# A change to a kernel

A Trainium2 kernel in raw Bass. Each change is traced through the code before it is run; then its result is given, and at the end why.

## The inputs

From the reference program:

~~~python
D_MODEL = 1024
BATCH = 1
SEQ = 256
DEPTH = 2
DEC_BATCH = 1
DEC_SEQ = 1024
PAST_LEN = 512
GRID_W = 64
HEAD_DIM = 64
NA_HEADS = 4
NA_KH = 8
NA_KW = 16
DIFF_HEADS = 4
DIFF_QK_DIM = 32
DIFF_V_DIM = 2 * DIFF_QK_DIM
FNET_GROUPS = 4
FNET_GROUP_DIM = 64
SWA_HEADS = 4
SWA_KV_HEADS = 2
SWA_WINDOW = 128
D_FF = 4 * D_MODEL
Q_BLOCK = 128
ROPE_BASE = 10000.0
NORM_EPS = 1e-6
NEG_INF = -1e30
NA_WIDTH = NA_HEADS * HEAD_DIM
DIFF_QK_WIDTH = DIFF_HEADS * 2 * DIFF_QK_DIM
DIFF_WIDTH = DIFF_HEADS * DIFF_V_DIM
FNET_WIDTH = FNET_GROUPS * FNET_GROUP_DIM
SWA_WIDTH = SWA_HEADS * HEAD_DIM
SWA_KV_WIDTH = SWA_KV_HEADS * HEAD_DIM
MIX_WIDTH = NA_WIDTH + DIFF_WIDTH + FNET_WIDTH + SWA_WIDTH
IN_WIDTH = 3 * NA_WIDTH + 2 * DIFF_QK_WIDTH + DIFF_WIDTH + FNET_WIDTH + SWA_WIDTH + 2 * SWA_KV_WIDTH
kernel_name = 'hybrid_diffusion_prefix_trunk_step'
~~~

The reference program's inputs, by name, type and shape:

~~~text
x_prompt: float32 [1, 256, 1024]
x_sample: float32 [1, 1024, 1024]
cache_na_k: float32 [1, 2, 512, 4, 64]
cache_na_v: float32 [1, 2, 512, 4, 64]
cache_diff_k: float32 [1, 2, 512, 4, 64]
cache_diff_v: float32 [1, 2, 512, 4, 64]
cache_swa_k: float32 [1, 2, 512, 2, 64]
cache_swa_v: float32 [1, 2, 512, 2, 64]
c: float32 [1, 1024]
c_ctx: float32 [1024]
w_ada: float32 [2, 1024, 6144]
b_ada: float32 [2, 6144]
norm1_g: float32 [2, 1024]
norm2_g: float32 [2, 1024]
w_in: float32 [2, 1024, 2304]
na_rpb: float32 [2, 4, 15, 31]
diff_lq1: float32 [2, 32]
diff_lk1: float32 [2, 32]
diff_lq2: float32 [2, 32]
diff_lk2: float32 [2, 32]
diff_subln_g: float32 [2, 64]
w_fourier: float32 [2, 256, 256]
swa_sink: float32 [2, 4]
w_out: float32 [2, 1024, 1024]
w_mlp1: float32 [2, 1024, 4096]
w_mlp2: float32 [2, 4096, 1024]
final_g: float32 [1024]
~~~

## The kernel

This version passes the check below. Parts that the changes do not touch are left out, as marked.

~~~python
import math
from contextlib import ExitStack
import numpy as np
import concourse.bass as bass
from concourse import mybir
F32 = mybir.dt.float32
F32R = mybir.dt.float32r
ALU = mybir.AluOpType
ACT = mybir.ActivationFunctionType
AX = mybir.AxisListType
P = 128
D = 1024
KT = D // P
SEQ, LAT, PAST, DEPTH = 256, 1024, 512, 2
TOK = LAT + SEQ
KEYS = LAT + PAST + SEQ
GRID_W, NA_KH, NA_KW = 64, 8, 16
ROWS = LAT // GRID_W
HD = 64
W_IN = 2304
D_FF = 4096
EPS = 1e-6
NEG = -1e30
ROPE_BASE = 10000.0
CHUNKS = [(0, 512), (512, 512), (1024, 256)]
NCH = len(CHUNKS)
UW = 256
FS = float(32) ** -0.5
QS = float(HD) ** -0.5
NU_IN, NU_OUT, NB = W_IN // UW, D // UW, D_FF // UW
U_LAYER = NU_IN + NU_OUT + 2 * NB
IN_UNITS = [("t", "A", "q"), ("t", "A", "k"), ("n", "na_v", 0), ("t", "B", "q"), ("t", "B", "k"), ("n", "df_v", 256),
            ("n", "fc", 512), ("t", "D", "q"), ("s", "D", "k")]
CREDIT = 2
def row_window(r):
    return min(max(r - NA_KH // 2, 0), ROWS - NA_KH)
def key_tile0(t):
    return min(max(t - 2, 0), ROWS // 2 - 5)
def constants():
    c = {}
    eye = np.eye(P, dtype=np.float32)
    i = np.arange(P)
    c["ident"] = eye
    c["ones"] = np.ones((P, KEYS), np.float32)
    c["headsum"] = (i[:, None] // HD == i[None, :] // HD).astype(np.float32)
    c["swap"] = np.stack([(i[:, None] == (i[None, :] ^ 8)), (i[:, None] == (i[None, :] ^ 16))]).astype(np.float32)
    ang = 2.0 * np.pi * np.outer(np.arange(HD), np.arange(HD)) / HD
    blk = np.kron(np.eye(2), np.cos(ang)), np.kron(np.eye(2), -np.sin(ang))
    c["dft_ch"] = np.stack(blk).astype(np.float32)
    for name, n in (("lat", LAT), ("ctx", SEQ)):
        a = 2.0 * np.pi * (np.outer(np.arange(n), np.arange(n)) % n) / n
        c["dft_" + name] = np.stack([np.cos(a), np.sin(a)]).astype(np.float32) / np.float32(math.sqrt(n * HD))
    rope = np.zeros((2, 2, P, LAT), np.float32)
    t = np.arange(LAT)
    for kind, d in enumerate((32, HD)):
        n = d // 2
        half = n // 2
        inv = np.float32(ROPE_BASE) ** (-np.arange(half, dtype=np.float32) / np.float32(half))
        for r in range(P):
            j = r % d
            pos = (t // GRID_W) if j < n else (t % GRID_W)
            a = pos.astype(np.float32) * inv[j % half]
            rope[kind, 0, r] = np.cos(a)
            rope[kind, 1, r] = np.sin(a) * (-1.0 if j % n < half else 1.0)
    c["rope"] = rope
    col = np.arange(GRID_W)
    cstart = np.clip(col - NA_KW // 2, 0, GRID_W - NA_KW)
    cmask = (col[None, :] >= cstart[:, None]) & (col[None, :] < cstart[:, None] + NA_KW)
    m = np.where(cmask, 0.0, NEG).astype(np.float32)
    c["na_mask"] = np.concatenate([np.tile(m, (1, 23)), np.tile(m.T, (1, 23))])
    q, k = i[:, None], i[None, :]
    prev, nxt = np.where(k >= q, 0.0, NEG), np.where(k <= q, 0.0, NEG)
    c["swa_mask_q"] = np.concatenate([prev, np.zeros((P, P)), nxt], 1).astype(np.float32)
    c["swa_mask_k"] = np.concatenate([nxt.T, np.zeros((P, P)), prev.T], 1).astype(np.float32)
    sel = np.zeros((2, P, P), np.float32)
    sel[0, 64, 64:] = 1.0
    sel[1, 64, :64] = 1.0
    c["sink_rows"] = sel
    c["lam_init"] = np.array([0.8 - 0.6 * math.exp(-0.3 * l) for l in range(DEPTH)], np.float32)
    c["pair"] = np.array([[1, 0], [0, 1], [1, 1]], np.float32)
    return c
CONST = constants()
def na_pattern(t):
    return {0: 0, 1: 1, 6: 3, 7: 4}.get(t, 2)
def attention_jobs():
    jobs, v = [], 0
    for kind, heads in (("B", [(h, s) for h in range(4) for s in range(2)]), ("A", [(h, 0) for h in range(4)]),
                        ("D", [(h, 0) for h in range(4)])):
        for h, s in heads:
            for c in range(NCH):
                jobs.append((kind, h, s, c, v))
            v += 1
    return jobs
# ... lines 94 to 109 left out
def key_steps(kind, c):
    if c == 2:
        return [(LAT + PAST + P * k, 0, SEQ, None) for k in range(2)]
    out = [(LAT + P * k, 0, 512, None) for k in range(PAST // P)]
    for kt in range(LAT // P):
        if kind == "B":
            out.append((kt * P, 0, 512, None))
            continue
        if kind == "A":
            ts = [t for t in range(4) if key_tile0(4 * c + t) <= kt < key_tile0(4 * c + t) + 5]
        else:
            ts = [t for t in range(4) if abs(4 * c + t - kt) <= 1]
        if ts:
            q0, n = ts[0] * P, len(ts) * P
            tab = (kt - 2 * c) * 512 + q0 if kind == "A" else (4 * c + ts[0] - kt + 1) * P
            out.append((kt * P, q0, n, tab))
    return out
JOBS = attention_jobs()
NJ = len(JOBS)
def n_pieces(j):
    return len(row_pieces(JOBS[j][0], JOBS[j][3]))
def n_steps(j):
    return len(key_steps(JOBS[j][0], JOBS[j][3]))
# ... lines 133 to 145 left out
SLOTS = attention_slots()
PIECES = sum(n_pieces(j) for j in range(NJ))
STEPS = sum(n_steps(j) for j in range(NJ))
# ... lines 149 to 153 left out
        gs.append(dict(form="cache", kind=kind, row=rows, unit=-1, col=LAT, n=PAST, dst=("k", kind, rows)))
# ... lines 155 to 168 left out
GROUPS = in_groups()
# ... lines 170 to 185 left out
NG, NT, NR, NN = len(GROUPS), _t, _r, _n
_h = 0
for _i, _g in enumerate(GROUPS):
    for _x in ([_g] if _g["form"] in ("t", "cache") else []) + ([GROUPS[_i - 1]] if _i and GROUPS[_i - 1]["form"] == "rope" else []):
        _x["hi"] = _h
        _h += 1
assert _h == NT and GROUPS[-1]["form"] != "rope"
def n_stores(g):
    n = 1 if g["nform"] != "t" else 0
    if g["t"] >= LAT // P:
        n += 2 if g["nform"] == "s" else (g["unit"] in (1, 2, 4, 5))
    return n
_b = [0, 0]
for _g in GROUPS:
    if _g["form"] == "n":
        _g["stored_before"] = _b[_g["ni"] % 2]
        _b[_g["ni"] % 2] += 16 * n_stores(_g)
N_BYTES = _b
NDFT = 2 * (LAT // P) + SEQ // P
DFT_USES = [len(range(s, NDFT, 4)) for s in range(4)]
def bias_parts(which):
    out = []
    if which == 0:
        for pi, t in enumerate((0, 1, 2, 6, 7)):
            for a in range(2):
                r = 2 * t + a
                w = row_window(r)
                out.append((a, pi * 640 + (w - 2 * key_tile0(t)) * 64, w - r + 11, NA_KH))
        return out
    r0 = 8 * (which - 1)
    for k in range(6):
        for b in range(2):
            rk = 2 * (2 * (which - 1) + k) + b
            rs = [r for r in range(r0, r0 + 8) if row_window(r) <= rk < row_window(r) + NA_KH]
            if rs:
                out.append((b, k * 512 + (rs[0] - r0) * 64, 11 - rk + rs[0], len(rs)))
    return out
BIAS_PARTS = [bias_parts(w) for w in range(3)]
ADDS = [(j, i) for j in range(NJ) for i, s in enumerate(key_steps(JOBS[j][0], JOBS[j][3])) if s[3] is not None]
ADD_INDEX = {ji: n for n, ji in enumerate(ADDS)}
NADD = len(ADDS)
ADD0 = [sum(1 for a in ADDS if a[0] < j) for j in range(NJ + 1)]
HEAD_DMAS = [{"B": 7, "A": 6, "D": 6}[JOBS[v * NCH][0]] + (3 if JOBS[v * NCH][2] == 0 else 0) for v in range(16)]
HEAD_IN = [16 * sum(HEAD_DMAS[u] for u in range(v + 1) if u % 2 == v % 2) for v in range(16)]
HEAD_ALL = [HEAD_IN[14], HEAD_IN[15]]
NV = NJ // NCH
PAIRS = [v for v in range(NV) if JOBS[v * NCH][0] != "B" and JOBS[v * NCH][1] % 2 == 1]
NAO = (len(PAIRS) + 2) * NCH
RECIP_AT, SCALE_AT, PAIR_AT = (0, 5), (1, 1), [(1, 3), (1, 5), (1, 7)]
T_USES = [sum(1 for i in range(NT) if i % 2 == b) for b in range(2)]
N_USES = [sum(1 for i in range(NN) if i % 2 == b) for b in range(2)]
R_USES = [sum(1 for i in range(NR) if i % 2 == b) for b in range(2)]
Q_LAYER = NU_OUT * NCH * 2 + NB * NCH * KT
M_LAYER = NB * NCH * 2
NORMS = 2 * DEPTH + 1
FT = KT * NCH
PHASES = 4
def trunk(nc, I, O):
    ctx = ExitStack()
    ctx.enter_context(nc.allow_non_contiguous_dma(reason="small vectors are laid over the partitions"))
    def sem(name):
        return ctx.enter_context(nc.semaphore(name))
# ... lines 248 to 251 left out
    W0 = H0 + 2 * KT * TOK * 4
    C0 = W0 + 3 * 16384 + 8192
    cur = {"c": C0}
    def at(name, shape, dt, off):
        size = 4 * int(np.prod(shape[1:]))
        assert off + size <= top, (name, off + size, top)
        return nc.alloc_sbuf_tensor_at(name, shape, dt, offset=off).ap(), off + size
    def put(name, shape, dt=F32):
        ap, cur["c"] = at(name, shape, dt, cur["c"])
        cur["c"] = -(-cur["c"] // 32) * 32
        return ap
    xT, _ = at("xT", [P, KT, TOK], F32, X0)
    h_hi, _ = at("h_hi", [P, KT, TOK], F32R, H0)
    h_lo, _ = at("h_lo", [P, KT, TOK], F32R, H0 + KT * TOK * 4)
# ... lines 266 to 268 left out
        b, _ = at(f"w_lo{s}", [P, 2048], F32R, o)
        w_hi.append(a)
        w_lo.append(b)
    stage, _ = at("stage", [P, 2048], F32, W0 + 3 * 16384)
# ... lines 273 to 290 left out
    TMP = cur["c"]
    def tmp(start=None):
        cur["c"] = TMP if start is None else start
    tmp()
# ... lines 295 to 317 left out
    off = H0
    for s in range(4):
        a, off = at(f"ada_w{s}", [P, KT, 512], F32, off)
        ada_w.append(a)
    m_row, _ = at("m_row", [3, 4, 512], F32, off)
    x_nat, _ = at("x_nat", [P, TOK // P, D], F32, W0)
    off = H0
    fc_n, off = at("fc_n", [P, TOK // P, 256], F32, off)
    dft_t = []
    for s in range(4):
        a, off = at(f"dft_t{s}", [P, 2, 512], F32, off)
        dft_t.append(a)
    f_ab, off = at("f_ab", [P, 4, 512], F32, off)
    w_f, off = at("w_f", [P, 2, 256], F32, off)
    dft_ch, off = at("dft_ch", [P, 2, P], F32, off)
    g_cs, off = at("g_cs", [P, 2, 2, 256], F32, off)
    off = H0
# ... lines 335 to 340 left out
    NP_RING = 8
    prob = []
    for s in range(NP_RING):
        a, off = at(f"prob{s}", [P, 512], F32, off)
        prob.append(a)
    assert off <= W0
    off = W0
    na_q, off = at("na_q", [P, 5 * 640], F32, off)
    na_k = []
    for c in range(2):
        a, off = at(f"na_k{c}", [P, 6 * 512], F32, off)
        na_k.append(a)
    o_b, off = at("o_b", [P, 2, TOK], F32, off)
    o_ad, off = at("o_ad", [P, TOK], F32, off)
    sb = []
    for s in range(2):
        a, off = at(f"sb{s}", [P, 512], F32, off)
        sb.append(a)
    assert off <= C0
    cur["c"] = TMP
    swa_q, swa_k = put("swa_q", [P, 384]), put("swa_k", [P, 384])
    sink_rows = put("sink_rows", [P, 2, P])
    mp = put("mp", [P, 4, 4])
    mcol = [put(f"mcol{i}", [P, 4]) for i in range(2)]
    junk = put("junk", [P, 2, 384])
    o_raw = [put(f"o_raw{i}", [P, TOK]) for i in range(2)]
    rden = put("rden", [P, TOK])
    den_c, den_r = put("den_c", [P, TOK // P]), put("den_r", [P, TOK // P])
    p_sink = put("p_sink", [P, 512])
    ao_hi = [put(f"ao_hi{i}", [P, 512], F32R) for i in range(NCH)]
    ao_lo = [put(f"ao_lo{i}", [P, 512], F32R) for i in range(NCH)]
    y_nat, _ = at("y_nat", [P, TOK // P, D], F32, W0)
    pad_zero, _ = at("pad_zero", [4, 23 * 127], F32, W0 + 40960)
    cur["c"] = TMP
    toe_m = put("toe_m", [P, 23 * 64])
    toe_t = [put(f"toe_t{i}", [P, 23 * 64]) for i in range(2)]
    bank = ctx.enter_context(nc.psum_tensor("bank", [P, 8, 512], F32))
    def scratch(name, shape):
        return nc.dram_tensor(name, shape, F32).ap()
    s_q = {k: scratch(f"s_q{k}", [2, 256, TOK]) for k in "ABD"}
    s_k = {k: scratch(f"s_k{k}", [2, 256 if k != "D" else P, KEYS]) for k in "ABD"}
    s_v = scratch("s_v", [TOK, 1024])
    s_o = scratch("s_o", [2, D, TOK])
    s_den, s_rden = scratch("s_den", [16, TOK]), scratch("s_rden", [16, TOK])
    s_mods = scratch("s_mods", [DEPTH, P, 96])
    PADR, PADC = 23, 127
    s_pad = scratch("s_pad", [DEPTH, 4, 2, PADR, PADC])
    s_ones = scratch("s_ones", [1, KEYS])
    s_toe = scratch("s_toe", [DEPTH, 4, 2, 64, PADR * 64])
    toe_in, toe_add = sem("toe_in"), sem("toe_add")
    toe_ld, toe_st = [sem(f"toe_ld{i}") for i in range(2)], [sem(f"toe_st{i}") for i in range(2)]
    phase, ones_in = sem("phase"), sem("ones_in")
    ada_ok, seen = sem("ada_ok"), sem("seen")
    const_in, pad_in = sem("const_in"), sem("pad_in")
    misc = sem("misc")
    xin = sem("xin")
    cond_rdy, cond_e, cond_d = sem("cond_rdy"), sem("cond_e"), sem("cond_d")
    ada_in = [sem(f"ada_in{i}") for i in range(4)]
    ada_rows, ada_copied, ada_used, ada_modp, ada_mods, ada_saved = (sem("ada_rows"), sem("ada_copied"), sem("ada_used"),
                                                          sem("ada_modp"), sem("ada_mods"), sem("ada_saved"))
    xt_full, xt_free = sem("xt_full"), sem("xt_free")
    small_in, small_rdy, mod_rdy = sem("small_in"), sem("small_rdy"), sem("mod_rdy")
    stage_full, whi_rdy, wlo_rdy, w_used = sem("stage_full"), sem("whi_rdy"), sem("wlo_rdy"), sem("w_used")
    n_sq, n_squ, n_std, n_rs, n_t, n_f, n_hi, n_lo = (sem("n_sq"), sem("n_squ"), sem("n_std"), sem("n_rs"), sem("n_t"),
                                                      sem("n_f"), sem("n_hi"), sem("n_lo"))
    z_full = sem("z_full")
    zf_rdy, rp_full, rp_1, rp_2, zr_rdy, zhi_rdy, zlo_rdy = (sem("zf_rdy"), sem("rp_full"), sem("rp_1"), sem("rp_2"),
                                                             sem("zr_rdy"), sem("zhi_rdy"), sem("zlo_rdy"))
    z_out = [sem(f"z_out{i}") for i in range(2)]
    vn_rdy = sem("vn_rdy")
# ... lines 411 to 436 left out
    def settle(e):
        e.sem_inc(seen, 1)
    def barrier(e, k):
        settle(e)
        e.drain().then_inc(phase, 1)
        e.wait_ge(phase, 5 * k)
        settle(e)
    SLOT_OUT = [0, 2, 1, 2]
    def unit_slot(n):
        if n < NU_IN:
            return n % 3
        if n < NU_IN + NU_OUT:
            return SLOT_OUT[n - NU_IN]
        b, down = divmod(n - NU_IN - NU_OUT, 2)
        return 2 if down else b % 2
    def unit_prev(n):
        if n < NU_IN:
            return n - 3 if n >= 3 else None
        if n < NU_IN + NU_OUT:
            return NU_IN + 1 if n == NU_IN + 3 else None
        return n - 2 if (n - NU_IN - NU_OUT) % 2 else n - 4
    def hi_unit(pool, l, n, slot, prev):
        pool.wait_ge(stage_full, (l * U_LAYER + n + 1) * 16)
        if prev is not None:
            pool.wait_ge(w_used, l * U_LAYER + prev + 1 + 1)
        settle(pool)
        pool.tensor_scalar(w_hi[slot], stage, 1.0, 0.0, ALU.mult, ALU.add).then_inc(whi_rdy, 1)
    def lo_unit(dve, l, n, slot):
        dve.wait_ge(whi_rdy, l * U_LAYER + n + 1)
        dve.tensor_tensor(w_lo[slot], stage, w_hi[slot].bitcast(F32), ALU.subtract).then_inc(wlo_rdy, 1)
    def load_unit(sp, l, n, src):
        sp.wait_ge(wlo_rdy, l * U_LAYER + n + 1)
        sp.dma_start(stage.rearrange("p (k n) -> p k n", k=src.shape[1]), src).then_inc(stage_full, 16)
# ... lines 470 to 473 left out
    w_ada_v = I["w_ada"].rearrange("l (k p) n -> l p k n", p=P)
    def norm_act(act, nn, x_at, final=None):
        def squares(c):
            c0, n = CHUNKS[c]
            x_at(act, c)
            for k in range(KT):
                i = (nn * NCH + c) * KT + k
                act.wait_ge(n_squ, i + 1)
                act.activation(sq[k % 2][:, :n], xT[:, k, c0:c0 + n], ACT.Square).then_inc(n_sq, 1)
            act.wait_ge(n_squ, (nn * NCH + c + 1) * KT + CREDIT)
            act.wait_ge(n_rs, nn * NCH + c + 1 + 1)
            act.activation(std[:, :n], bank[:, 6 + c % 2, :n], ACT.Sqrt, bias=eps_c, scale=1.0 / D).then_inc(n_std, 1)
        def upper(c):
            c0, n = CHUNKS[c]
            for k in range(KT):
                i = (nn * NCH + c) * KT + k
                act.wait_ge(n_f, i + 1 + CREDIT)
                act.activation(h_hi[:, k, c0:c0 + n], hf[k % 2][:, :n], ACT.Copy).then_inc(n_hi, 1)
# ... lines 492 to 499 left out
    def norm_pe(pe, nn, c):
        n = CHUNKS[c][1]
        for k in range(KT):
            i = (nn * NCH + c) * KT + k
            if k == 0:
                pe.wait_ge(n_std, nn * NCH + c + 1)
            pe.wait_ge(n_sq, i + 1)
            pe.matmul(bank[:, 6 + c % 2, :n], ones, sq[k % 2][:, :n], start=(k == 0),
                      stop=(k == KT - 1)).then_inc(n_squ, 1)
# ... lines 509 to 517 left out
            def lower(k):
                dve.wait_ge(n_hi, q * KT + k + 1 + CREDIT)
                dve.tensor_tensor(h_lo[:, k, c0:c0 + n], hf[k % 2][:, :n], h_hi[:, k, c0:c0 + n].bitcast(F32),
                                  ALU.subtract).then_inc(n_lo, 1)
# ... lines 522 to 529 left out
    def norm_pool(pool, nn, scale, shift, final=False):
        for c in range(NCH):
            n = CHUNKS[c][1]
            cd = 1 if c == 2 else 0
            for k in range(KT):
# ... lines 535 to 542 left out
                pool.tensor_scalar(hf[k % 2][:, :n], xr[k % 2][:, :n], scale(k, cd), shift(k, cd), ALU.mult,
                                   ALU.add).then_inc(n_f, 1)
    def ones_row(n):
        return s_ones[0:1, 0:n]
    def fourier_store(sp, l, c):
        c0, n = CHUNKS[c]
        for m in range(2):
            sp.wait_ge(f_lo, (l * NCH + c) * 2 + m + 1)
            for part, src in ((0, ao_hi[m]), (1, ao_lo[m])):
                sp.dma_start(s_o[part, 512 + m * P:512 + (m + 1) * P, c0:c0 + n], src[:, :n].bitcast(F32)
                             ).then_inc(f_out[m], 16)
    def y_ev_at(t):
        return (min(t // 4, 2) + 1) * KT
    block = ctx.enter_context(nc.Block())
    @block.sync
    def _(sp):
        sp.sem_inc(ada_ok, 1)
        for dst, src in ((ident, I["k_ident"]), (ones, I["k_ones"][:, 0:P]), (headsum, I["k_headsum"]),
                         (swap, I["k_swap"].rearrange("s p n -> p s n")), (pair, I["k_pair"]),
                         (fin_a[:, :, 0], I["final_g"].rearrange("(k p) -> p k", p=P))):
            sp.dma_start(dst, src).then_inc(const_in, 16)
        sp.dma_start(cond[:, :, 0], I["c"].rearrange("b (k p) -> p (b k)", p=P)).then_inc(const_in, 16)
        sp.dma_start(cond[:, :, 1], I["c_ctx"].rearrange("(k p) -> p k", p=P)).then_inc(const_in, 16)
        for t in range(TOK // P):
            src = I["x_sample"][0, t * P:(t + 1) * P] if t < LAT // P else I["x_prompt"][0, t * P - LAT:(t + 1) * P - LAT]
# ... lines 568 to 582 left out
        with sp.Fori(0, DEPTH) as l:
# ... lines 584 to 599 left out
            def store(g):
# ... lines 601 to 616 left out
                if t >= LAT // P:
                    r0 = t * P - LAT
                    if name:
                        sp.dma_start(O[name][0, l, r0:r0 + P].rearrange("t h d -> t (h d)"), vn[s]).then_inc(vn_out[s], 16)
                    if form == "s":
                        sp.dma_start(O["o_sw_k"][0, l, r0:r0 + P].rearrange("t h d -> t (h d)"), vn[s][:, 0:P]
# ... lines 623 to 625 left out
            for g in GROUPS:
                if g["form"] == "cache":
                    if g["i"]:
                        sp.wait_ge(z_full, l * NG + g["i"])
                    sp.dma_start(cache_n, cache_src[g["kind"]][0, l].rearrange("(t p) h d -> p t (h d)", p=P)[
                        :, :, g["row"]:g["row"] + P]).then_inc(cache_in, 16)
                if g.get("first_of_unit") and g["unit"] + 2 < NU_IN:
                    u = g["unit"] + 2
# ... lines 634 to 671 left out
            def load_head(v):
# ... lines 673 to 676 left out
                S = head_in[b]
                if kind == "B":
# ... lines 679 to 681 left out
                    for (row, part), (rk, pk) in zip(parts_q, parts_k):
                        sp.dma_start(q1[b][row:row + 32].bitcast(F32), s_q["B"][part, r0:r0 + 32]).then_inc(S, 16)
                        sp.dma_start(k1[b][rk:rk + 32].bitcast(F32), s_k["B"][pk, r0:r0 + 32]).then_inc(S, 16)
                    sp.dma_start(k1[b][96:97].bitcast(F32), ones_row(KEYS)).then_inc(S, 16)
                else:
                    r0 = h * 64
                    rk = h * 64 if kind == "A" else (h // 2) * 64
                    for part in range(2):
                        sp.dma_start(q1[b][part * 64:part * 64 + 64].bitcast(F32), s_q[kind][part, r0:r0 + 64]
                                     ).then_inc(S, 16)
                        sp.dma_start(k1[b][part * 64:part * 64 + 64].bitcast(F32), s_k[kind][0, rk:rk + 64]
                                     ).then_inc(S, 16)
                    sp.dma_start(q2[b][0:64].bitcast(F32), s_q[kind][0, r0:r0 + 64]).then_inc(S, 16)
                    sp.dma_start(k2[b][0:64].bitcast(F32), s_k[kind][1, rk:rk + 64]).then_inc(S, 16)
                if half == 0:
                    c0 = {"A": h * 64, "B": 256 + h * 64, "D": 896 + (h // 2) * 64}[kind]
# ... lines 698 to 706 left out
            def load_bias(h, which):
                dst = (na_q, na_k[0], na_k[1])[which]
                for half, c0, r, n in BIAS_PARTS[which]:
                    sp.dma_start(dst[half * 64:half * 64 + 64, c0:c0 + n * 64],
                                 s_toe[l, h, min(which, 1), :, r * 64:(r + n) * 64]).then_inc(b_in[which], 16)
            stored = [0]
            def denominators(v):
# ... lines 714 to 726 left out
            def store_out(kind, h2, c):
                i = stored[0]
                s = i % NCH
                c0, n = CHUNKS[c]
                r0 = {"A": 0, "B": 256, "D": 768}[kind] + h2 * P
                sp.wait_ge(ao_l, l * NAO + i + 1)
                for part, src in ((0, ao_hi[s]), (1, ao_lo[s])):
                    sp.dma_start(s_o[part, r0:r0 + P, c0:c0 + n], src[:, :n].bitcast(F32)).then_inc(ao_out[s], 16)
                stored[0] += 1
            load_head(0)
# ... lines 737 to 778 left out
            def load_up(b):
                load_unit(sp, l, NU_IN + NU_OUT + 2 * b, w1_v[l, :, :, bass.ds(b * UW, UW)])
            def load_down(b):
                load_unit(sp, l, NU_IN + NU_OUT + 2 * b + 1, w2_v[l, :, bass.ds(b * 2, 2), :])
# ... lines 783 to 791 left out
        for t in range(TOK // P):
            sp.wait_ge(y_ev, y_ev_at(t))
            dst = O["y_sample"][0, t * P:(t + 1) * P] if t < LAT // P else O["y_prompt"][0, t * P - LAT:(t + 1) * P - LAT]
            sp.dma_start(dst, y_nat[:, t]).then_inc(y_out, 16)
        sp.wait_ge(y_out, (TOK // P) * 16)
    SMALL0, SMALL = 0, 9
    @block.gpsimd
    def _(pool):
# ... lines 800 to 803 left out
        with pool.Fori(0, DEPTH) as l:
# ... lines 805 to 808 left out
            def turned(g):
                r = g["ri"]
                pool.wait_ge(zf_rdy, l * NR + r + 1)
                pool.wait_ge(rope_in[r % 2], l * R_USES[r % 2] * 16 + (r // 2 + 1) * 16)
                pool.wait_ge(zr_rdy, l * NR + r + 1)
                pool.tensor_tensor(rp2[r % 2], zf[r % 2], rope_t[r % 2][:, 0], ALU.mult).then_inc(rp_2, 1)
# ... lines 815 to 822 left out
            for tab in (na_q, na_k[0], na_k[1]):
                pool.memset(tab, NEG).then_inc(b_init, 1)
            barrier(pool, l * PHASES + 4)
            for u in range(NU_OUT):
# ... lines 827 to 833 left out
            def block_(b, bb, last):
                for c in range(NCH):
                    n_ = CHUNKS[c][1]
                    for m in range(2):
# ... lines 838 to 841 left out
                        settle(pool)
                        pool.tensor_scalar(m_hi[buf][:, m, :n_], m_f[m][:, :n_], 1.0, 0.0, ALU.mult, ALU.add
                                           ).then_inc(mhi_rdy, 1)
                    if c == 0 and not last:
# ... lines 846 to 848 left out
                    u = NU_IN + NU_OUT + b * 2 + 3
                    hi_unit(pool, l, u, 2, u - 2)
            with pool.Fori(0, NB // 2 - 1) as i:
                for bb in range(2):
                    block_(i * 2 + bb, bb, False)
            for bb in range(2):
                block_(NB - 2 + bb, bb, bb == 1)
            barrier(pool, l * PHASES + 5)
        norm_pool(pool, 2 * DEPTH, lambda k, cd: fin_a[:, k, 0:1], lambda k, cd: zero8[:, 0:1], final=True)
    @block.scalar
    def _(act):
        act.sem_inc(ada_copied, CREDIT)
        act.sem_inc(n_std, CREDIT)
        act.sem_inc(n_hi, CREDIT)
        act.sem_inc(r_rdy, 4)
        act.wait_ge(misc, 1)
        for l in range(DEPTH):
            for r in range(2):
                act.dma_start(s_pad[l, :, r].rearrange("h a b -> h (a b)"), pad_zero).then_inc(pad_in, 16)
        act.wait_ge(pad_in, 4 * 16)
        for l in range(DEPTH):
            for r in range(2):
                for h in range(4):
                    act.dma_start(s_pad[l, h, r, 4:19, 48:79], (I["na_rpb"] if r == 0 else I["na_rpb_rev"])[l, h]
                                 ).then_inc(pad_in, 16)
        act.wait_ge(pad_in, (4 + 16) * 16)
        for l in range(DEPTH):
            for h in range(4):
                for r in range(2):
                    off = ((l * 4 + h) * 2 + r) * PADR * PADC + 63
                    src = bass.AP(tensor=s_pad.tensor, offset=off, ap=[[PADC, PADR], [-1, 64], [1, 64]])
                    act.dma_start(s_toe[l, h, r].rearrange("c (r k) -> r c k", k=64), src).then_inc(toe_in, 16)
        act.wait_ge(toe_in, DEPTH * 8 * 16)
        act.dma_start(toe_m, I["k_na_mask"]).then_inc(toe_ld[0], 16)
        def toe_rows(i):
            return s_toe[i // 4, i % 4].rearrange("r c x -> (r c) x")
        for i in range(DEPTH * 4 + 1):
            if i < DEPTH * 4:
                if i >= 2:
                    act.wait_ge(toe_st[i % 2], (i // 2) * 16)
                act.dma_start(toe_t[i % 2], toe_rows(i)).then_inc(toe_ld[i % 2], 16)
            if i:
                act.wait_ge(toe_add, i)
                act.dma_start(toe_rows(i - 1), toe_t[(i - 1) % 2]).then_inc(toe_st[(i - 1) % 2], 16)
        for b in range(2):
            act.wait_ge(toe_st[b], DEPTH * 2 * 16)
        act.wait_ge(const_in, 8 * 16)
        act.activation(cond_t[:, 0], cond, ACT.Exp, scale=-1.0).then_inc(cond_e, 1)
        with act.Fori(0, DEPTH) as l:
            for n in range(12):
                act.wait_ge(ada_rows, l * 12 + n + 1)
                act.wait_ge(ada_used, l * 12 + n + 1)
                act.activation(m_row[0:2, n % 4], bank[0:2, n % 2, :], ACT.Copy).then_inc(ada_copied, 1)
        barrier(act, 1)
        with act.Fori(0, DEPTH) as l:
            def upper(g, src):
                s = g["hi"] % 2
                if g["hi"] >= 2:
                    act.wait_ge(z_out[s], l * T_USES[s] * 32 + (g["hi"] // 2) * 32)
                act.activation(z_hi[s][:, :g["n"]], src[:, :g["n"]], ACT.Copy, scale=g.get("scale", 1.0)
                               if g["form"] != "rope" else 1.0).then_inc(zhi_rdy, 1)
            def evacuate(g):
                act.wait_ge(z_full, l * NG + g["i"] + 1)
                src = bank[:, g["i"] % 4]
                if g["form"] in ("t", "cache"):
                    upper(g, src)
                elif g["form"] == "rope":
                    r = g["ri"]
                    act.wait_ge(rp_full, l * NR + r + 1)
# ... lines 918 to 944 left out
            def max_row(j):
                kind, _, _, c, v = JOBS[j]
                c0, n = CHUNKS[c]
                r, dst = (96, q1[v % 2]) if kind == "B" else (64, q2[v % 2])
                act.wait_ge(m_rowp, l * NJ + j + 1)
                act.activation(dst[r:r + 1, c0:c0 + n], bank[r:r + 1, 7, :n], ACT.Copy, scale=-1.0).then_inc(m_rdy, 1)
            def exponentials(j, i):
                kind = JOBS[j][0]
# ... lines 953 to 965 left out
            def sink_row(j):
                _, h, _, c, v = JOBS[j]
                c0, n = CHUNKS[c]
                act.wait_ge(pv_done, l * STEPS + STEP0[j])
                act.wait_ge(m_rdy, l * NJ + j + 1)
                act.activation(p_sink[64:65, :n], q2[v % 2][64:65, c0:c0 + n].bitcast(F32), ACT.Exp,
                               bias=sink_c[64:65, h:h + 1]).then_inc(sink_p, 1)
            def upper_out(idx, src, n):
                s = idx % NCH
                if idx >= NCH:
                    act.wait_ge(ao_out[s], l * (NAO // NCH) * 32 + (idx // NCH) * 32)
                act.activation(ao_hi[s][:, :n], src, ACT.Copy).then_inc(ao_h, 1)
            def upper_pair(v, c):
                c0, n = CHUNKS[c]
                act.wait_ge(o_mul, l * NV + v + 1)
                upper_out(PAIRS.index(v) * NCH + c, o_ad[:, c0:c0 + n], n)
            def take(j):
                c0, n = CHUNKS[JOBS[j][3]]
                v = JOBS[j][4]
                act.wait_ge(pv_done, l * STEPS + STEP0[j + 1])
                if v >= 2:
                    act.wait_ge(o_mul, l * NV + v - 1)
                act.activation(o_raw[v % 2][:, c0:c0 + n], bank[:, 5 + j % 2, :n], ACT.Copy).then_inc(o_free, 1)
# ... lines 989 to 1020 left out
            def x_at(e, c):
                e.wait_ge(q_free, l * Q_LAYER + (NU_OUT - 1) * NCH * 2 + c * 2 + 2 + CREDIT)
            norm_act(act, l * 2 + 1, x_at)
            def block_(b, bb):
                for c in range(NCH):
                    n = CHUNKS[c][1]
                    for m in range(2):
                        x = b * 6 + (c * 2 + m)
                        act.wait_ge(p1_full, l * M_LAYER + x + 1)
                        act.wait_ge(sqr_rdy, l * M_LAYER + x + 1)
                        act.activation(m_r[m][:, :n], bank[:, (bb * 6 + c * 2 + m) % 4, :n], ACT.Relu).then_inc(r_rdy, 1)
# ... lines 1032 to 1037 left out
        def rows(c):
            n = CHUNKS[c][1]
            for k in range(KT):
                i = c * KT + k
                act.wait_ge(y_full, i + 1 + CREDIT)
                act.activation(y_nat[:, 4 * c:4 * c + n // P, k * P:(k + 1) * P],
                               bank[:, i % 4, :n].rearrange("p (t f) -> p t f", f=P), ACT.Copy).then_inc(y_ev, 1)
        norm_act(act, 2 * DEPTH, lambda e, c: None, final=rows)
    @block.vector
    def _(dve):
        dve.sem_inc(n_rs, CREDIT)
        dve.sem_inc(n_lo, CREDIT)
        dve.sem_inc(wlo_rdy, 1)
        dve.sem_inc(ada_mods, 1)
        dve.sem_inc(rp_1, CREDIT)
        dve.sem_inc(zr_rdy, CREDIT)
        dve.sem_inc(q_free, CREDIT)
        dve.sem_inc(sqr_rdy, CREDIT)
        dve.sem_inc(mlo_rdy, CREDIT)
        dve.memset(eps_c, EPS)
        dve.memset(zero8, 0.0)
        dve.memset(pad_zero, 0.0).then_inc(misc, 1)
        for i in range(DEPTH * 4):
            dve.wait_ge(toe_ld[i % 2], (i // 2 + 1) * 16 + (16 if i % 2 == 0 else 0))
            dve.tensor_tensor(toe_t[i % 2], toe_t[i % 2], toe_m, ALU.add).then_inc(toe_add, 1)
        dve.wait_ge(cond_e, 1)
        dve.tensor_scalar(cond_t[:, 1], cond_t[:, 0], 1.0, None, ALU.add).then_inc(cond_d, 1)
        dve.wait_ge(cond_d, 1)
        dve.reciprocal(cond_t[:, 2], cond_t[:, 1]).then_inc(cond_d, 1)
        dve.wait_ge(cond_d, 2)
        dve.tensor_tensor(cond, cond, cond_t[:, 2], ALU.mult).then_inc(cond_d, 1)
        for i in range(FT):
            c, k = divmod(i, KT)
            c0, n = CHUNKS[c]
            dve.wait_ge(xt_full, i + 1)
            dve.tensor_copy(xT[:, k, c0:c0 + n], bank[:, 4 + i % 4, :n]).then_inc(xt_free, 1)
        with dve.Fori(0, DEPTH) as l:
            dve.wait_ge(ada_modp, l + 1)
            dve.wait_ge(ada_ok, l + 1)
            dve.tensor_copy(mods.rearrange("p a b -> p (a b)"), bank[:, 3, 0:96]).then_inc(ada_mods, 1)
        barrier(dve, 1)
        with dve.Fori(0, DEPTH) as l:
            dve.wait_ge(small_in, l * SMALL * 16 + (SMALL0 + SMALL) * 16)
            for w in range(2):
                for cd in range(2):
                    g0 = 8 * (3 * w + 1)
                    dve.scalar_tensor_tensor(out=mod_a[:, w, :, cd], in0=mods[:, g0:g0 + KT, cd], scalar=1.0,
                                             in1=gains[:, w], op0=ALU.add, op1=ALU.mult).then_inc(mod_rdy, 1)
            dve.tensor_tensor_reduce(rp1[:, 0:32], lam_v[:, 0], lam_v[:, 1], 1.0, 0.0, ALU.mult, ALU.add,
                                     lam_s[:, 0:1]).then_inc(lam_d, 1)
            dve.tensor_tensor_reduce(rp1[:, 32:64], lam_v[:, 2], lam_v[:, 3], 1.0, 0.0, ALU.mult, ALU.add,
                                     lam_s[:, 1:2]).then_inc(lam_d, 1)
            def lower(g, src, scale):
                s = g["hi"] % 2
                n = g["n"]
                dve.wait_ge(zhi_rdy, l * NT + g["hi"] + 1)
                dve.scalar_tensor_tensor(out=z_lo[s][:, :n], in0=src[:, :n], scalar=scale, in1=z_hi[s][:, :n].bitcast(F32),
                                         op0=ALU.mult, op1=ALU.subtract).then_inc(zlo_rdy, 1)
            def evacuate(g):
                if g["form"] in ("t", "cache"):
                    lower(g, bank[:, g["i"] % 4], g.get("scale", 1.0))
                if g["i"] and GROUPS[g["i"] - 1]["form"] == "rope":
# ... lines 1100 to 1105 left out
                    dve.wait_ge(rp_2, l * NR + r + 1 + CREDIT)
                    dve.tensor_tensor(zr[0], rp1, rp2[r % 2], ALU.add).then_inc(zr_rdy, 1)
                    lower(p, zr[0], 1.0)
                if g.get("fourth_of_unit") and g["unit"] + 2 < NU_IN:
# ... lines 1110 to 1139 left out
            dve.tensor_tensor(lam_s[:, 4:5], lam_s[:, 3:4], lam_s[:, 2:3], ALU.subtract).then_inc(lam_d, 1)
            dve.tensor_scalar(lam_s[:, 6:7], lam_i, -1.0, 1.0, ALU.mult, ALU.add).then_inc(lam_d, 1)
            dve.wait_ge(lam_d, l * 5 + 4)
            dve.tensor_tensor(lam_s[:, 5:6], lam_s[:, 4:5], lam_i, ALU.subtract)
            dve.tensor_tensor(sub_g[:, 1:2], sub_g[:, 0:1], lam_s[:, 6:7], ALU.mult).then_inc(lam_d, 1)
            dve.wait_ge(lam_d, l * 5 + 5)
            def table_ready(kind, h, which):
                if kind == "A":
                    n = 16 * len(BIAS_PARTS[which])
                    dve.wait_ge(b_in[which], l * 4 * n + (h + 1) * n)
# ... lines 1150 to 1171 left out
            def maxima(j):
                kind, _, _, c, _ = JOBS[j]
                nt = CHUNKS[c][1] // P
                np_ = len({q[1] for q in row_pieces(kind, c)}) + (kind == "D")
                dve.wait_ge(s1_max, l * PIECES + PIECE0[j + 1])
                if j >= 2:
                    dve.wait_ge(m_rowp, l * NJ + j - 1)
                dve.tensor_reduce(mcol[j % 2][:, 0:nt], mp[:, 0:nt, 0:np_], AX.X, ALU.max).then_inc(m_col, 1)
            def add_bias(j, i):
                kind, h, _, c, _ = JOBS[j]
                _, _, n, tab = key_steps(kind, c)[i]
                a, si = ADD_INDEX[(j, i)], STEP0[j] + i
                dve.wait_ge(s2_full, l * STEPS + si + 1)
                table_ready(kind, h, 1 + c)
                if a >= 2:
                    pj, pi = ADDS[a - 2]
                    dve.wait_ge(p_rdy, l * STEPS + STEP0[pj] + pi + 1)
                table = (na_k[c] if kind == "A" else swa_k)[:, tab:tab + n]
                dve.tensor_tensor(sb[a % 2][:, :n], bank[:, 3 + si % 2, :n], table, ALU.add).then_inc(s2_add, 1)
            def invert(v):
                dve.wait_ge(den_in, l * NV * 16 + (v + 1) * 16)
                if v:
                    dve.wait_ge(rden_out, l * NV * 16 + v * 16)
                dve.reciprocal(den_r, den_c).then_inc(den_rdy, 1)
            def scale(v):
# ... lines 1197 to 1208 left out
                else:
                    dve.tensor_tensor(raw, raw, rden[o], ALU.mult).then_inc(o_diff, 1)
                    dve.wait_ge(o_diff, l * 4 + h + 1)
                    dve.scalar_tensor_tensor(out=o_b[o, h // 2], in0=raw, scalar=lam_s[o, 5:6], in1=o_b[o, h // 2],
                                             op0=ALU.mult, op1=ALU.add).then_inc(o_mul, 1)
            def lower_out(idx, src, n):
                dve.wait_ge(ao_h, l * NAO + idx + 1)
                dve.tensor_tensor(ao_lo[idx % NCH][:, :n], src, ao_hi[idx % NCH][:, :n].bitcast(F32), ALU.subtract
                                  ).then_inc(ao_l, 1)
            def lower_pair(v, c):
                c0, n = CHUNKS[c]
                lower_out(PAIRS.index(v) * NCH + c, o_ad[:, c0:c0 + n], n)
# ... lines 1221 to 1254 left out
            def residual(l, gate, q, bk, k, c):
                c0, n = CHUNKS[c]
                cd = 1 if c == 2 else 0
                dve.wait_ge(q_full, q + 1)
                x = xT[:, k, c0:c0 + n]
                dve.scalar_tensor_tensor(out=x, in0=bank[:, bk, :n], scalar=mods[:, gate + k, cd:cd + 1], in1=x,
                                         op0=ALU.mult, op1=ALU.add).then_inc(q_free, 1)
            for u in range(3):
                lo_unit(dve, l, NU_IN + u, unit_slot(NU_IN + u))
# ... lines 1264 to 1286 left out
                def down(c):
                    for k in range(KT):
                        q = b * (NCH * KT) + (NU_OUT * NCH * 2 + c * KT + k)
                        residual(l, 40, l * Q_LAYER + q, 4 + k % 2, k, c)
# ... lines 1291 to 1308 left out
    def _(pe):
# ... lines 1310 to 1312 left out
        pe.sem_inc(y_full, CREDIT)
        pe.wait_ge(const_in, 8 * 16)
        pe.wait_ge(xin, (TOK // P) * 16)
        for i in range(FT):
# ... lines 1317 to 1325 left out
            def columns(n):
                pe.wait_ge(ada_copied, l * 12 + n + 1 + CREDIT)
                if n == 0:
                    pe.wait_ge(ada_mods, l + 1)
                for j in range(4):
                    x = (n * 4 + j) * 2
                    mm = pe.matmul(bank[:, 3, x:x + 2], m_row[0:3, n % 4, j * P:(j + 1) * P], pair, start=True, stop=True)
                    if j == 3 and n < 11:
                        mm.then_inc(ada_used, 1)
                return mm
# ... lines 1336 to 1347 left out
        def three(out, a_hi, a_lo, b_hi, b_lo, first, last):
            x = pe.matmul(out, a_hi, b_hi, start=first, stop=False)
            pe.matmul(out, a_hi, b_lo, start=False, stop=False)
            return x, pe.matmul(out, a_lo, b_hi, start=False, stop=last)
        with pe.Fori(0, DEPTH) as l:
# ... lines 1353 to 1386 left out
            def swapped(g):
                r = g["ri"]
                pe.wait_ge(zf_rdy, l * NR + r + 1)
                pe.wait_ge(rp_1, l * NR + r + 1)
                pe.matmul(bank[:, 4 + r % 2], swap[:, 0 if g["kind"] == "B" else 1], zf[r % 2], start=True, stop=True
                          ).then_inc(rp_full, 1)
# ... lines 1393 to 1440 left out
            def piece(j, p):
                kind, _, _, c, v = JOBS[j]
                t, _, key0, n, _ = row_pieces(kind, c)[p]
                gi = PIECE0[j] + p
                if c == 0 and p == 0:
                    pe.wait_ge(head_in[v % 2], l * HEAD_ALL[v % 2] + HEAD_IN[v])
                if gi >= 3:
                    pe.wait_ge(s1_max, l * PIECES + gi - 2)
                q0 = CHUNKS[c][0] + t * P
                rows = 96 if kind == "B" else P
                pe.matmul(bank[:, gi % 3, :n], q1[v % 2][0:rows, q0:q0 + P], k1[v % 2][0:rows, key0:key0 + n],
                          start=True, stop=True).then_inc(s1_full, 1)
            def max_row(j):
                kind, _, _, c, _ = JOBS[j]
                r = 96 if kind == "B" else 64
                pe.wait_ge(m_col, l * NJ + j + 1)
                if j:
                    pe.wait_ge(m_rdy, l * NJ + j)
                for t in range(CHUNKS[c][1] // P):
                    mm = pe.matmul(bank[r:r + 1, 7, t * P:(t + 1) * P], mcol[j % 2][:, t:t + 1], ident, start=True, stop=True)
                mm.then_inc(m_rowp, 1)
# ... lines 1462 to 1479 left out
            def values(j, i):
# ... lines 1481 to 1493 left out
                pe.matmul(ob[:, q0:q0 + n], vv[h % 2][:, key0 // P], prob[si % NP_RING][:, :n],
                          start=(i == 0 and kind != "D"), stop=(i == len(steps) - 1)).then_inc(pv_done, 1)
            due = False
            for slot in SLOTS:
# ... lines 1498 to 1514 left out
            for x in range(2 * NCH):
                n = CHUNKS[x % NCH][1]
                pe.wait_ge(sn_sq, l * 6 + x + 1)
                pe.matmul(bank[:, x, :n], headsum, prob[x][:, :n], start=True, stop=True).then_inc(sn_full, 1)
            barrier(pe, l * PHASES + 4)
            for u in range(NU_OUT):
# ... lines 1521 to 1581 left out
        def rows(c):
            for k in range(KT):
                i = c * KT + k
                pe.wait_ge(n_f, (2 * DEPTH * NCH + c) * KT + k + 1 + CREDIT)
                if i >= 4:
                    pe.wait_ge(y_ev, i - 3)
                for t in range(CHUNKS[c][1] // P):
                    mm = pe.transpose(bank[:, i % 4, t * P:(t + 1) * P], hf[k % 2][:, t * P:(t + 1) * P], ident)
                mm.then_inc(y_full, 1)
# ... lines 1591 to 1595 left out
_INS = ["x_prompt", "x_sample", "cache_na_k", "cache_na_v", "cache_diff_k", "cache_diff_v", "cache_swa_k", "cache_swa_v",
        "c", "c_ctx", "w_ada", "b_ada", "norm1_g", "norm2_g", "w_in", "na_rpb", "diff_lq1", "diff_lk1", "diff_lq2",
        "diff_lk2", "diff_subln_g", "w_fourier", "swa_sink", "w_out", "w_mlp1", "w_mlp2", "final_g"]
_OUTS = [("y_prompt", (1, SEQ, D)), ("y_sample", (1, LAT, D)), ("o_na_k", (1, DEPTH, SEQ, 4, HD)),
         ("o_na_v", (1, DEPTH, SEQ, 4, HD)), ("o_df_k", (1, DEPTH, SEQ, 4, HD)), ("o_df_v", (1, DEPTH, SEQ, 4, HD)),
         ("o_sw_k", (1, DEPTH, SEQ, 2, HD)), ("o_sw_v", (1, DEPTH, SEQ, 2, HD))]
def kernel(**inputs):
    import concourse.bacc as bacc
    from concourse.bass_utils import run_bass_kernel_spmd as run
    nc = bacc.Bacc("TRN2", target_bir_lowering=False, num_devices=1, dynamic_dma_scratch_size=1024)
    arrays = {n: np.ascontiguousarray(inputs[n]) for n in _INS}
    arrays["na_rpb_rev"] = np.ascontiguousarray(arrays["na_rpb"][..., ::-1, ::-1])
    arrays.update({"k_" + n: a for n, a in CONST.items()})
    I = {n: nc.dram_tensor("in_" + n, a.shape, F32, kind="ExternalInput").ap() for n, a in arrays.items()}
    O = {n: nc.dram_tensor("out_" + n, shape, F32, kind="ExternalOutput").ap() for n, shape in _OUTS}
    trunk(nc, I, O)
    r = run(nc, [{"in_" + n: a for n, a in arrays.items()}], core_ids=[0])
    return tuple(r.results[0]["out_" + n] for n, _ in _OUTS)
~~~

## The check

Each version is built for the chip and then run in the instruction-level simulator with its race detector on. The run must end, and the outputs must be finite and agree with the reference within bounds. A version can fail by a data race, a semaphore race, a deadlock, NaN or inf, wrong values, a read of memory that it has not written, or a refusal by the build. The simulator fills memory that was never written with NaN and refuses most reads of bytes that still belong to an earlier tile.

## Change 1, to the kernel above

~~~diff
--- before.py
+++ after.py
@@ -31,6 +31,7 @@
 U_LAYER = NU_IN + NU_OUT + 2 * NB
 IN_UNITS = [("t", "A", "q"), ("t", "A", "k"), ("n", "na_v", 0), ("t", "B", "q"), ("t", "B", "k"), ("n", "df_v", 256),
             ("n", "fc", 512), ("t", "D", "q"), ("s", "D", "k")]
+BR, BC = 2 * NA_KH - 1, 2 * NA_KW - 1
 CREDIT = 2
 def row_window(r):
     return min(max(r - NA_KH // 2, 0), ROWS - NA_KH)
@@ -63,11 +64,7 @@
             rope[kind, 0, r] = np.cos(a)
             rope[kind, 1, r] = np.sin(a) * (-1.0 if j % n < half else 1.0)
     c["rope"] = rope
-    col = np.arange(GRID_W)
-    cstart = np.clip(col - NA_KW // 2, 0, GRID_W - NA_KW)
-    cmask = (col[None, :] >= cstart[:, None]) & (col[None, :] < cstart[:, None] + NA_KW)
-    m = np.where(cmask, 0.0, NEG).astype(np.float32)
-    c["na_mask"] = np.concatenate([np.tile(m, (1, 23)), np.tile(m.T, (1, 23))])
+    c["neg"] = np.full((P, BR * GRID_W), NEG, np.float32)
     q, k = i[:, None], i[None, :]
     prev, nxt = np.where(k >= q, 0.0, NEG), np.where(k <= q, 0.0, NEG)
     c["swa_mask_q"] = np.concatenate([prev, np.zeros((P, P)), nxt], 1).astype(np.float32)
@@ -210,7 +207,7 @@
             for a in range(2):
                 r = 2 * t + a
                 w = row_window(r)
-                out.append((a, pi * 640 + (w - 2 * key_tile0(t)) * 64, w - r + 11, NA_KH))
+                out.append((a, pi * 640 + (w - 2 * key_tile0(t)) * 64, w - r + NA_KH - 1, NA_KH))
         return out
     r0 = 8 * (which - 1)
     for k in range(6):
@@ -218,8 +215,21 @@
             rk = 2 * (2 * (which - 1) + k) + b
             rs = [r for r in range(r0, r0 + 8) if row_window(r) <= rk < row_window(r) + NA_KH]
             if rs:
-                out.append((b, k * 512 + (rs[0] - r0) * 64, 11 - rk + rs[0], len(rs)))
+                out.append((b, k * 512 + (rs[0] - r0) * 64, NA_KH - 1 - rk + rs[0], len(rs)))
     return out
+STRIPS = [[(8, 49, 0, 1, NA_KW), (0, 8, 0, 0, NA_KW), (57, 7, 48, 0, NA_KW)],
+          [(7, 49, 0, 1, NA_KW), (0, 7, 1, 1, 8), (56, 8, 49, 1, 8), (0, 16, 0, 0, 8), (48, 16, 56, 0, 8)]]
+def check_strips():
+    col = np.arange(GRID_W)
+    cstart = np.clip(col - NA_KW // 2, 0, GRID_W - NA_KW)
+    cmask = (col[None, :] >= cstart[:, None]) & (col[None, :] < cstart[:, None] + NA_KW)
+    for mask, strips in ((cmask, STRIPS[0]), (cmask.T, STRIPS[1])):
+        got = np.zeros_like(mask)
+        for o, n, i, st, w in strips:
+            for x in range(n):
+                got[o + x, i + st * x:i + st * x + w] = True
+        assert (got == mask).all()
+check_strips()
 BIAS_PARTS = [bias_parts(w) for w in range(3)]
 ADDS = [(j, i) for j in range(NJ) for i, s in enumerate(key_steps(JOBS[j][0], JOBS[j][3])) if s[3] is not None]
 ADD_INDEX = {ji: n for n, ji in enumerate(ADDS)}
@@ -370,10 +380,6 @@
     ao_hi = [put(f"ao_hi{i}", [P, 512], F32R) for i in range(NCH)]
     ao_lo = [put(f"ao_lo{i}", [P, 512], F32R) for i in range(NCH)]
     y_nat, _ = at("y_nat", [P, TOK // P, D], F32, W0)
-    pad_zero, _ = at("pad_zero", [4, 23 * 127], F32, W0 + 40960)
-    cur["c"] = TMP
-    toe_m = put("toe_m", [P, 23 * 64])
-    toe_t = [put(f"toe_t{i}", [P, 23 * 64]) for i in range(2)]
     bank = ctx.enter_context(nc.psum_tensor("bank", [P, 8, 512], F32))
     def scratch(name, shape):
         return nc.dram_tensor(name, shape, F32).ap()
@@ -383,16 +389,12 @@
     s_o = scratch("s_o", [2, D, TOK])
     s_den, s_rden = scratch("s_den", [16, TOK]), scratch("s_rden", [16, TOK])
     s_mods = scratch("s_mods", [DEPTH, P, 96])
-    PADR, PADC = 23, 127
-    s_pad = scratch("s_pad", [DEPTH, 4, 2, PADR, PADC])
     s_ones = scratch("s_ones", [1, KEYS])
-    s_toe = scratch("s_toe", [DEPTH, 4, 2, 64, PADR * 64])
-    toe_in, toe_add = sem("toe_in"), sem("toe_add")
-    toe_ld, toe_st = [sem(f"toe_ld{i}") for i in range(2)], [sem(f"toe_st{i}") for i in range(2)]
+    s_toe = scratch("s_toe", [DEPTH, 4, 2, GRID_W, BR * GRID_W])
+    toe_neg, toe_in = sem("toe_neg"), sem("toe_in")
     phase, ones_in = sem("phase"), sem("ones_in")
     ada_ok, seen = sem("ada_ok"), sem("seen")
-    const_in, pad_in = sem("const_in"), sem("pad_in")
-    misc = sem("misc")
+    const_in = sem("const_in")
     xin = sem("xin")
     cond_rdy, cond_e, cond_d = sem("cond_rdy"), sem("cond_e"), sem("cond_d")
     ada_in = [sem(f"ada_in{i}") for i in range(4)]
@@ -861,37 +863,21 @@
         act.sem_inc(n_std, CREDIT)
         act.sem_inc(n_hi, CREDIT)
         act.sem_inc(r_rdy, 4)
-        act.wait_ge(misc, 1)
         for l in range(DEPTH):
-            for r in range(2):
-                act.dma_start(s_pad[l, :, r].rearrange("h a b -> h (a b)"), pad_zero).then_inc(pad_in, 16)
-        act.wait_ge(pad_in, 4 * 16)
-        for l in range(DEPTH):
-            for r in range(2):
-                for h in range(4):
-                    act.dma_start(s_pad[l, h, r, 4:19, 48:79], (I["na_rpb"] if r == 0 else I["na_rpb_rev"])[l, h]
-                                 ).then_inc(pad_in, 16)
-        act.wait_ge(pad_in, (4 + 16) * 16)
-        for l in range(DEPTH):
-            for h in range(4):
-                for r in range(2):
-                    off = ((l * 4 + h) * 2 + r) * PADR * PADC + 63
-                    src = bass.AP(tensor=s_pad.tensor, offset=off, ap=[[PADC, PADR], [-1, 64], [1, 64]])
-                    act.dma_start(s_toe[l, h, r].rearrange("c (r k) -> r c k", k=64), src).then_inc(toe_in, 16)
-        act.wait_ge(toe_in, DEPTH * 8 * 16)
-        act.dma_start(toe_m, I["k_na_mask"]).then_inc(toe_ld[0], 16)
-        def toe_rows(i):
-            return s_toe[i // 4, i % 4].rearrange("r c x -> (r c) x")
-        for i in range(DEPTH * 4 + 1):
-            if i < DEPTH * 4:
-                if i >= 2:
-                    act.wait_ge(toe_st[i % 2], (i // 2) * 16)
-                act.dma_start(toe_t[i % 2], toe_rows(i)).then_inc(toe_ld[i % 2], 16)
-            if i:
-                act.wait_ge(toe_add, i)
-                act.dma_start(toe_rows(i - 1), toe_t[(i - 1) % 2]).then_inc(toe_st[(i - 1) % 2], 16)
-        for b in range(2):
-            act.wait_ge(toe_st[b], DEPTH * 2 * 16)
+            for h in range(0, 4):
+                act.dma_start(s_toe[l, h].rearrange("r c x -> (r c) x"), I["k_neg"]).then_inc(toe_neg, 16)
+        act.wait_ge(toe_neg, DEPTH * 4 * 16)
+        row = BR * GRID_W
+        for strips in ((STRIPS[0], STRIPS[1][:3]), ([], STRIPS[1][3:])):
+            for l, h, r in [(l, h, r) for l in range(DEPTH) for h in range(4) for r in range(2)]:
+                    rpb = I["na_rpb"] if r == 0 else I["na_rpb_rev"]
+                    for o, n, i, st, w in strips[r]:
+                        src = bass.AP(tensor=rpb.tensor, offset=(l * 4 + h) * BR * BC + (i - o) + NA_KW - 1,
+                                      ap=[[BC, BR], [st - 1, n], [1, w]])
+                        dst = bass.AP(tensor=s_toe.tensor, offset=((l * 4 + h) * 2 + r) * GRID_W * row + o * row + i,
+                                      ap=[[GRID_W, BR], [row + st, n], [1, w]])
+                        act.dma_start(dst, src).then_inc(toe_in, 16)
+            act.wait_ge(toe_in, DEPTH * 4 * (6 if strips[0] else 8) * 16)
         act.wait_ge(const_in, 8 * 16)
         act.activation(cond_t[:, 0], cond, ACT.Exp, scale=-1.0).then_inc(cond_e, 1)
         with act.Fori(0, DEPTH) as l:
@@ -1056,10 +1042,6 @@
         dve.sem_inc(mlo_rdy, CREDIT)
         dve.memset(eps_c, EPS)
         dve.memset(zero8, 0.0)
-        dve.memset(pad_zero, 0.0).then_inc(misc, 1)
-        for i in range(DEPTH * 4):
-            dve.wait_ge(toe_ld[i % 2], (i // 2 + 1) * 16 + (16 if i % 2 == 0 else 0))
-            dve.tensor_tensor(toe_t[i % 2], toe_t[i % 2], toe_m, ALU.add).then_inc(toe_add, 1)
         dve.wait_ge(cond_e, 1)
         dve.tensor_scalar(cond_t[:, 1], cond_t[:, 0], 1.0, None, ALU.add).then_inc(cond_d, 1)
         dve.wait_ge(cond_d, 1)
~~~

### Trace

**Step 1. The hunks in order.**
- `BR, BC = 2 * NA_KH - 1, 2 * NA_KW - 1` gives 15 and 31.
- The constant `na_mask` goes; `neg` comes, [128, 960] of `NEG`.
- In `bias_parts`, row offset 11 becomes `NA_KH - 1` = 7, twice.
- `STRIPS` and `check_strips()` are new and run on the host.
- SBUF tensors `pad_zero`, `toe_m`, `toe_t` go, with a reset of `cur["c"]`.
- DRAM `s_pad` goes and `s_toe` shrinks to [2, 4, 2, 64, 960]. Semaphores `toe_add`, `toe_ld`, `toe_st`, `pad_in`, `misc` go; `toe_neg` comes.
- The ACT prologue becomes 8 fill DMAs and two batches of strip DMAs.
- The DVE prologue loses the `pad_zero` memset and the add loop.

**Step 2. Do names and shapes hold?** `I` is built from `CONST`, so `I["k_neg"]` exists as [128, 960]. `s_toe[l, h].rearrange("r c x -> (r c) x")` is [128, 960]. They match. `col`, removed from `constants`, is not used by the lines after it there. `BR`, `GRID_W` and `NEG` are all defined before `CONST = constants()`.

**Step 3. Does the assertion in `check_strips` hold?**
`cstart` is clip(c−8, 0, 48).
- Query-major: (8,49,0,1,16) gives rows 8..56 starting at 0..48; rows 0..7 start at 0; rows 57..63 start at 48. That is the mask exactly.
- Key-major: (7,49,0,1,16) gives key k = 7..55 the queries k−7..k+8. Queries 0..7 all begin at column 0 and reach keys 0..15, which is (0,16,0,0,8). Queries 56..63 begin at 48 and reach keys 48..63, which is (48,16,56,0,8).
- Keys 0..6 add queries k+1..k+8 by (0,7,1,1,8). For k=0 the union is 0..8, and query 8 has cstart 0. For k=6 it is 0..14, and query 14 has cstart 6.
- Keys 56..63 add k−7..k by (56,8,49,1,8). For k=63 the union is 56..63; query 55 covers 47..62 and is rightly absent.
- Key 16 gets 9..24; query 8 covers only 0..15. Key 47 gets 40..55; query 56 begins at 48. The assertion holds.

**Step 4. Are the source values right and in bounds?** The wanted column for r=0 is key − query + 15. With row o+x and column i+st·x+y this is (i−o)+15+(st−1)x+y, which is `(i - o) + NA_KW - 1` with steps `st - 1` and 1.
- (8,49,0,1): base 7, step 0, columns 7..22.
- (0,8,0,0): base 15, step −1, x to 7: 8..30.
- (57,7,48,0): base 6, x to 6: lowest 0, highest 21.

For r=1 the reversed array at 30−(k−q+15) is q−k+15, again column minus row plus 15. (7,49): base 8, to 23. (0,7,1,1,8): base 16, to 23. (56,8,49,1,8): base 8, to 15. (0,16,0,0,8): base 15, lowest 0, highest 22. (48,16,56,0,8): base 23, lowest 8, highest 30.

The largest flat index is 7·465 + 14·31 + 30 = 3719 of 3720. A source may repeat elements, by the Trainium skill's DMA page, so the zero step is legal.

**Step 5. Are the destinations distinct and in bounds?** The pattern is `[[GRID_W, BR], [row + st, n], [1, w]]` with `row` = 960. Each table row holds 15 blocks of 64; a strip writes 8 or 16 columns inside each block and never passes column 63. Row steps 960 or 961 land in distinct rows, so no element is named twice. The last address of the last table is 63·960 + 14·64 + 63 = 63·960 + 959, its last element.

The largest strip has 15·49 = 735 runs, far under 65,535 per engine.

**Step 6. Do DMAs in flight write the same bytes?** The skill's DMA page says that two DMAs are ordered only by a completion semaphore.
- The fills write separate [l, h] blocks; there are 8, and `wait_ge(toe_neg, DEPTH * 4 * 16)` is 128, all of them.
- Batch one, r=0: rows 8..56, 0..7, 57..63. r=1: rows 7..55, 0..6, 56..63. Disjoint even as whole row ranges.
- Batch two, r=1 only: rows 0..15 and 48..63, disjoint from each other. They do overlap batch one: key 7, queries 0..7 are written by both.

Batch one has 3+3 DMAs for each of 8 (l, h): 48, or 768. The wait is 2·4·6·16 = 768, before any second-batch issue. Batch two adds 16, total 64, or 1024; the wait is 2·4·8·16 = 1024. Neither wait can be met by a later DMA, as none has been issued. Closed.

**Step 7. Do the readers index the smaller table correctly?** `load_bias` takes `r * 64:(r + n) * 64`.
- which=0: row 0 has window 0, start 7, ends at 14. Row 15 has window 8, start 0. Row 4 has start 7, as does its window 0; row 6 has window 2, start 3, rows 3..10. All within 0..14.
- Key tables: start 7 − rk + rs[0]. `rs` is consecutive, as `row_window` is monotone, and each r − rk lies between −7 and 7, so start and end lie within 0..14.

The rows skipped formerly were padding 4..18; the shift from 11 to 7 matches. Unwritten table columns stay `NEG` from the fill, and formerly rpb + (−1e30) rounded to the same value.

**Step 8. Who orders these writes before `load_bias` on SP?** ACT waits for 1024 on `toe_in` before `barrier(act, 1)`. `barrier` waits for 5 increments of `phase`, so an engine past it knows ACT arrived. SP's own barrier lines are left out; the ACT side keeps its place.

**Step 9. Which order did the removed blocks carry?** `misc` ordered `pad_zero` with its reader; both go together. `eps_c` and `zero8` lose the memset after them. Their printed readers, the Sqrt in `norm_act` and the final `norm_pool`, come after barrier 1, where DVE's `e.drain().then_inc(phase, 1)` follows the memsets. `toe_ld`, `toe_add` and `toe_st` lose increments and waits in the same hunks. DVE's next instruction waits for `cond_e`, which ACT raises after its DMA waits; those depend only on DMAs, so no cycle arises. Fewer SBUF tensors are live at startup, and no printed `put` follows the removed reset.

**Step 10. Weighing.** No fault was found in values, bounds, counts or order. The riskiest new access is the second strip batch, which rewrites cells of the first; `act.wait_ge(toe_in, DEPTH * 4 * (6 if strips[0] else 8) * 16)` at 768 closes it. A small doubt remains over left-out lines that might use a removed name. The forecast is a pass.

Verdict before the run: it passes the check (chance of passing: 90 in 100).

### Result

The version passed the check.

## Why change 1 passed

A near version failed with a data race:

~~~text
RaceCondition: Single-core race (core 0)
WRITE(s_toe) without proper synchronization with prior op WRITE(s_toe) that updates toe_in to 64, but this WRITE only waited on toe_in >= 0. Both are SDMA packets (numbered per (queue, engine) ring, over the whole run, in the order their producers registered them): prior is packets on HWDGE queue of Activation (qActDynamicHW) engines 0,1,2,3,4,5,6,7,8,9,10,11,12,13,14 (#11 on engine 0); current is packets on HWDGE queue of Activation (qActDynamicHW) engines 0,1,2,3,4,5,6,7,8,9,10,11,12,13,14 (#12 on engine 0): same ring (engine 0), but no packet from #11 up to (not including) #12 carries DMB o [cut]
[cut]
~~~

From that version to this one:

~~~diff
--- before.py
+++ after.py
@@ -219,5 +219,5 @@
     return out
 STRIPS = [[(8, 49, 0, 1, NA_KW), (0, 8, 0, 0, NA_KW), (57, 7, 48, 0, NA_KW)],
-          [(7, 49, 0, 1, NA_KW), (0, 16, 0, 0, 8), (0, 7, 1, 1, 8), (48, 16, 56, 0, 8), (56, 8, 49, 1, 8)]]
+          [(7, 49, 0, 1, NA_KW), (0, 7, 1, 1, 8), (56, 8, 49, 1, 8), (0, 16, 0, 0, 8), (48, 16, 56, 0, 8)]]
 def check_strips():
     col = np.arange(GRID_W)
@@ -869,9 +869,8 @@
         act.wait_ge(toe_neg, DEPTH * 4 * 16)
         row = BR * GRID_W
-        for l in range(DEPTH):
-            for h in range(4):
-                for r in range(2):
+        for strips in ((STRIPS[0], STRIPS[1][:3]), ([], STRIPS[1][3:])):
+            for l, h, r in [(l, h, r) for l in range(DEPTH) for h in range(4) for r in range(2)]:
                     rpb = I["na_rpb"] if r == 0 else I["na_rpb_rev"]
-                    for o, n, i, st, w in STRIPS[r]:
+                    for o, n, i, st, w in strips[r]:
                         src = bass.AP(tensor=rpb.tensor, offset=(l * 4 + h) * BR * BC + (i - o) + NA_KW - 1,
                                       ap=[[BC, BR], [st - 1, n], [1, w]])
@@ -879,4 +878,5 @@
                                       ap=[[GRID_W, BR], [row + st, n], [1, w]])
                         act.dma_start(dst, src).then_inc(toe_in, 16)
+            act.wait_ge(toe_in, DEPTH * 4 * (6 if strips[0] else 8) * 16)
         act.wait_ge(const_in, 8 * 16)
         act.activation(cond_t[:, 0], cond, ACT.Exp, scale=-1.0).then_inc(cond_e, 1)
@@ -886,5 +886,4 @@
                 act.wait_ge(ada_used, l * 12 + n + 1)
                 act.activation(m_row[0:2, n % 4], bank[0:2, n % 2, :], ACT.Copy).then_inc(ada_copied, 1)
-        act.wait_ge(toe_in, DEPTH * 4 * 8 * 16)
         barrier(act, 1)
         with act.Fori(0, DEPTH) as l:
~~~

The place most likely to break is the r = 1 table, where strips share cells. `(7, 49, 0, 1, NA_KW)` and `(0, 16, 0, 0, 8)` both write key row 7, queries 0 to 7. The Trainium skill's DMA page orders two DMAs only by a completion semaphore.

`STRIPS[1][:3]` covers rows 7..55, 0..6 and 56..63, which are disjoint. `STRIPS[1][3:]` covers rows 0..15 and 48..63, disjoint from each other. Between the batches stands `act.wait_ge(toe_in, DEPTH * 4 * (6 if strips[0] else 8) * 16)`. The first batch posts 8 × 6 × 16 = 768, exactly the awaited value, before any second-batch issue.

The near version put `(0, 16, 0, 0, 8)` straight after `(7, 49, 0, 1, NA_KW)`, with no wait inside the loops. Three r = 0 strips bring `toe_in` to 48 and the first r = 1 strip to 64. The message names that prior write at 64, and says that the next write waited only on `toe_in >= 0`. Its engines 0 to 14 fit the outer dimension `BR` = 15.

By the offset formula both strips put the same value in a shared cell, so that race likely leaves the bytes right on a chip (not run).

The trace in hindsight. The forecast was right. Step 6 decided it: it named one row of the shared cells, row 7 with queries 0..7 (rows 8..14, among others, share cells too), and closed them all with the wait at 768.

Step 7 holds two false statements. "Row 4 has start 7, as does its window 0": row 4 has window 0, so its start is 0 − 4 + 7 = 3. "The rows skipped formerly were padding 4..18": the old `s_pad[l, h, r, 4:19, 48:79]` put the bias in rows 4..18, and the padding rows were 0..3 and 19..22. The conclusion stands, since 11 − 4 = 7.

Step 8 rested on SP's left-out barrier line; the pass settles that doubt for the simulator, and step 10's doubt about removed names.

To carry over. When a table is filled by several DMAs issued without waits, intersect the destination rows and columns of every pair, even where both write equal values. Overlapping pairs need something between them that proves the first one complete, such as a wait that takes in its full completion count.
